# A change to a kernel

A Trainium2 kernel in raw Bass. Each change is traced through the code before it is run; then its result is given, and at the end why.

## The inputs

From the reference program:

~~~python
D_MODEL = 1024
BATCH = 1
SEQ = 256
DEPTH = 1
HEAD_DIM = 64
N_HEADS_FOX = 8
N_HEADS_MOBA = 8
FOX_WIDTH = N_HEADS_FOX * HEAD_DIM
MOBA_WIDTH = N_HEADS_MOBA * HEAD_DIM
MIX_WIDTH = FOX_WIDTH + MOBA_WIDTH
IN_WIDTH = 3 * FOX_WIDTH + 3 * MOBA_WIDTH + N_HEADS_FOX
Q_BLOCK = 128
MOBA_BLOCK = 256
MOBA_TOPK = 3
MOBA_Q_CHUNK = 64
NUM_BUCKETS = 32
MAX_DISTANCE = 128
N_EXPERTS = 32
TOP_K = 4
D_EXPERT = D_MODEL
SWIGLU_LIMIT = 7.0
SWIGLU_ALPHA = 1.702
EXPERT_ROW_BLOCK = 128
RMS_EPS = 1e-6
D_FF = 2816
F_GROUPS = 4
F_GROUP_CH = 128
F_WIDTH = F_GROUPS * F_GROUP_CH
DA_HEADS = 4
DA_HEAD_DIM = 64
DA_V_DIM = 2 * DA_HEAD_DIM
QK_WIDTH = DA_HEADS * 2 * DA_HEAD_DIM
V_WIDTH = DA_HEADS * DA_V_DIM
GATE_WIDTH = 2 * D_MODEL
IN_WIDTH_2 = F_WIDTH + 2 * QK_WIDTH + V_WIDTH + GATE_WIDTH
REL_BUCKETS = 32
REL_MAX_DIST = 128
NORM_EPS = 1e-6
SUBLN_EPS = 1e-5
_drawn_inputs = setup_inputs
def setup_inputs(seed=0):
    out = dict(first_inputs(seed))
    for name, value in second_inputs(seed + 1).items():
        if name != "x":
            out[name + "_2"] = value
    return out
def setup_inputs(seed=0):
    import zlib
    import numpy as np
    out = dict(_drawn_inputs(seed))
    spreads = {}
    factors = {'g_post_ffn': 3.39,
     'b_router': 2.841,
     'b_gate_up': 8.0,
     'b_down': 8.0,
     'ffn1_norm_2': 6.884,
     'mix_norm_2': 4.402,
     'lambda_q2_2': 37.52,
     'lambda_k2_2': 200.0,
     'subln_g_2': 179.325,
     'ffn2_norm_2': 29.562,
     'final_norm_2': 22.516,
     'rel_bias_2': 7.101,
     'lambda_k1_2': 4.118}
    for name, (base, spread) in spreads.items():
        noise = np.random.default_rng([zlib.crc32(name.encode()), seed]).standard_normal(out[name].shape)
        drawn = base * np.exp(spread * noise) if base else spread * noise
        out[name] = jnp.asarray(drawn.astype(out[name].dtype))
    for name, factor in factors.items():
        out[name] = (out[name] * factor).astype(out[name].dtype)
    return out
~~~

## The kernel

This version passes the check below. Parts that the changes do not touch are left out, as marked.

~~~python
import math
from contextlib import ExitStack
import concourse.bass as bass
import numpy as np
from concourse import mybir
F32 = mybir.dt.float32
F32R = mybir.dt.float32r
I32 = mybir.dt.int32
U32 = mybir.dt.uint32
ALU = mybir.AluOpType
ACT = mybir.ActivationFunctionType
AX = mybir.AxisListType.X
# ... lines 13 to 72 left out
def two_blocks(nc, a, const1, const2, out):
    with ExitStack() as ctx:
# ... lines 75 to 351 left out
        mv = mark()
        PIECESV = len(pieces)
# ... lines 354 to 358 left out
        HALF_GATES = mv[0] + KT
# ... lines 360 to 417 left out
        def last_piece(u):
            return next(n for n in (PIECES0, wo1_done, PIECESV, PIECES1, len(pieces)) if u["pieces"][-1] < n) - 1
# ... lines 420 to 600 left out
        def _(act):
# ... lines 602 to 616 left out
            def split_until(p):
                while split[0] <= p:
                    q = split[0]
                    if q in (0, 2):
                        act.wait_ge(sem("win_half" if q else "win_quarter"), 16)
                    elif q == 4 or pieces[q][0] != pieces[q - 1][0]:
                        slab_wait(act, pieces[q][0])
                    if q >= 4:
                        act.wait_ge(sem("piece_mm"), q - 3)
                    w, high, _ = piece_views(q)
                    f(high, w).then_inc(sem("split_high"), 1)
                    split[0] += 1
# ... lines 629 to 634 left out
            def copy_units(u0, u1):
                waiting = None
                for u in units[u0:u1]:
                    split_until(min(u["pieces"][-1] + 3, last_piece(u)))
                    if u["op"] in SUMMED:
                        act.wait_ge(*u["ready"])
                        f(second_of(u), PS[:, u["i"] % 4, T:2 * T]).then_inc(sem("unit_second"), 1)
                        if waiting is not None:
                            finish(waiting)
                        waiting = u
                        continue
                    if waiting is not None:
                        finish(waiting)
                        waiting = None
                    if u["eng"] != "A":
                        continue
                    src = PS[:, u["i"] % 4, 0:(T if u["kind"] == "T" else HALF)]
                    act.wait_ge(*u["ready"])
                    if u["op"] == "scale":
                        ins = nc.scalar.mul(u["dst"], src, DH ** -0.5)
                    else:
                        ins = f(u["dst"], src)
                    ins.then_inc(sem("unit_A"), 1)
                if waiting is not None:
                    finish(waiting)
            def norm(k, scale, bias):
                for tt in range(TT):
                    if k > 2 and tt and scale is not None:
                        split_until(split[0])
# ... lines 664 to 685 left out
            def norm_columns(k, scale, bias):
                if k >= 2:
                    split_until(split[0])
# ... lines 689 to 719 left out
            def post_norms_and_norm(scale, bias):
# ... lines 721 to 728 left out
                split_until(split[0])
# ... lines 730 to 733 left out
            split_until(1)
# ... lines 735 to 739 left out
            copy_units(m0[0], m0[0] + 6)
# ... lines 741 to 743 left out
            copy_units(m0[0] + 6, FORGET)
# ... lines 745 to 748 left out
            copy_units(FORGET, m1[0])
# ... lines 750 to 754 left out
            for p in range(NHEAD // 2 + 1):
# ... lines 756 to 778 left out
                if p in split_at:
                    split_until(PIECES0 + split_at[p])
            split_until(PIECES0 + 5)
# ... lines 782 to 784 left out
            split_until(wo1_done - 1)
            load_root()
            post_norm_and_norm(AB[:, 24:32], AB[:, 16:24])
            act.wait_ge(sem("router_part_mm"), 1)
            f(RPART, PS[:, 4, 0:T]).then_inc(sem("router_part"), 1)
            act.wait_ge(sem("router_max"), 1)
            for tt in range(TT):
                f(RT[:, tt, 16:20], RT[:, tt, 0:4], ACT.Exp, bias=RT[:, tt, 24:25],
                  accum_out=RT[:, tt, 25:26])
                f(RT[:, tt, 32:64], LG[:, tt, :], ACT.Exp, bias=RT[:, tt, 24:25]).then_inc(sem("router_exp"), 1)
            for h in range(2):
                act.wait_ge(sem("htok_mm"), 3 + h)
                f(XN[:, 1, h * HALF:(h + 1) * HALF], PS[:, 2 + h, :]).then_inc(sem("token_rows"), 1)
            act.wait_ge(sem("gates_mm"), 1)
            f(GTT, PS[:, 6, 0:T]).then_inc(sem("gates_sb"), 1)
            for s in ("sig", "sgt_sb", "y_A"):
                act.sem_inc(sem(s), 1)
            act.wait_ge(sem("counted"), 1)
            def gate(n, c):
                act.wait_ge(sem("gate_min"), n)
                act.wait_ge(sem("gated"), n - 1)
                f(SIG, GC, ACT.Sigmoid, scale=1.702).then_inc(sem("sig"), 1)
            def selections(b):
                def body(n, c):
                    act.wait_ge(sem("sgt_mm"), n)
                    f(SGT[b][c % INL], PS[:, ROW_BANK[c % INL], 0:T]).then_inc(sem("sgt_sb"), 1)
                return body
            def result(banks):
                def body(n, c):
                    act.wait_ge(sem("expert_down_mm"), n)
                    f(YS[c % INL], PS[:, banks[c % INL], :]).then_inc(sem("y_A"), 1)
                return body
            with act.Fori(0, NE // ACT_TURN) as i:
                for q in range(ACT_TURN):
                    e = i * ACT_TURN + q
                    n = load_count(act, e)
                    chunks(act, n, e, gate, [sem("sig")])
                    if q == 0:
                        chunks(act, n, e, result(EARLY_DOWN_BANK), [sem("y_A")])
                    chunks(act, n, e, selections(q % 2), [sem("sgt_sb")])
                    if q:
                        chunks(act, n, e, result(DOWN_BANK), [sem("y_A")])
            with crowded(act):
                to_spare(act, ("sig", "sgt_sb", "y_A"))
                with act.Fori(0, NE) as e:
                    for c in range(INL, NCH):
                        gate(spare(e, c), c)
                        selections(0)(spare(e, c), c)
                        result(DOWN_BANK)(spare(e, c), c)
                act.wait_ge(sem("combined"), spare(NE - 1, NCH - 1))
            load_root()
            act.wait_ge(sem("combined"), done(NE))
            post_norms_and_norm(VC[:, R_F1:R_F1 + 8], None)
            copy_units(m1[0], m2[0])
            split_until(down_done[0] - 1)
            load_root()
            norm(3, VC[:, R_MN:R_MN + 8], None)
            copy_units(m2[0], mv[0])
            act.wait_ge(sem("lam_dots"), 1)
            f(ST[0:1, 76:78], ST[0:1, 74:76], ACT.Exp).then_inc(sem("lam_exp"), 1)
            for g in range(4):
                if g:
                    split_until(PIECESV + g - 1)
                act.wait_ge(sem("four_mm"), g + 1)
                f(YT[:, g, :], PS[:, 6 + g % 2, 0:T]).then_inc(sem("four_sb"), 1)
            for t in range(8 + 2):
                if 2 <= t < 10:
                    s = t - 2
                    act.wait_ge(sem("diff_turned"), s + 1)
                    if s >= 2:
                        act.wait_ge(sem("diff_mixed"), s - 1)
                    f(PT2[:, s % 2, :], PS[:, 6 + s % 2, 0:T]).then_inc(sem("diff_turned_sb"), 1)
                if t < 8:
                    b = t % 3
                    act.wait_ge(sem("diff_max"), t + 1)
                    if t >= 3:
                        act.wait_ge(sem("diff_turned"), t - 2)
                    if t == 0:
                        act.wait_ge(sem("four_sb"), 4)
                        act.wait_ge(sem("four_mm"), 4)
                    for c in range(2):
                        ins = f(PD[b][:, c, :], PS[:, DIFF_BANKS[t % 2][c], 0:T], ACT.Exp,
# ... lines 867 to 872 stand in the diff
                f(area(11264 + s * P, P), PS[:, 4 + s // 4, (s % 4) * P:(s % 4 + 1) * P], ACT.Square,
                  accum_out=ST[:, 40 + s:41 + s]).then_inc(sem("sub_sums"), 1)
            act.wait_ge(sem("sub_scales"), 1)
            f(ST[:, 56:64], ST[:, 48:56], ACT.Sqrt).then_inc(sem("sub_sums"), 1)
            f(YTH, YT).then_inc(sem("fourier_high"), 1)
            copy_units(mv[0], HALF_GATES)
            act.wait_ge(sem("sub_turned"), 2)
            f(OTH[:, 2:4, :], PS[:, 7, :].rearrange("p (h t) -> p h t", h=2), scale=ST[:, 73:74]).then_inc(sem("sub_sb"), 1)
            copy_units(HALF_GATES, m3[0])
            for j in range(KT):
                split_until(branch_pieces[j] + 4)
                act.wait_ge(sem("merged"), j + 1)
                f(MH[:, j, :], MSUM[j % 2]).then_inc(sem("merged_high"), 1)
            split_until(wo_done - 1)
            load_root()
            norm(4, VC[:, R_F2:R_F2 + 8], None)
            copy_units(m3[0], m4[0])
            split_until(len(pieces) - 1)
            load_root()
            norm(5, None, None)
        @block.tensor
        def _(pe):
            mm = nc.tensor.matmul
            def three(out_, lhs, rhs, first, last, **kw):
                mm(out_, lhs[0], rhs[0], start=first, stop=False, **kw)
                mm(out_, lhs[0], rhs[1], start=False, stop=False, **kw)
                return mm(out_, lhs[1], rhs[0], start=False, stop=last, **kw)
            def pair(bank, high, low, k, first, last):
                mm(PS[:, bank, :].rearrange("p (a t) -> p a t", a=2), high, HT_PAIR[:, :, k, :], start=first, stop=False,
                   skip_group_check=True)
                return mm(PS[:, bank, 0:T], low, HT_PAIR[:, 0, k, :], start=False, stop=last, skip_group_check=True)
            def keep_on(n, bank):
                for _ in range(n):
                    mm(PS[:, bank, HALF - P:HALF], ident, ident, start=True, stop=True, skip_group_check=True)
            def tok_rows(p, tt, parts, kt0, bank, first, last):
                _, high, low = piece_views(p)
                t0 = slice(tt * P, (tt + 1) * P)
                for k in range(2):
                    ins = three(PS[:, bank, :], [x[:, kt0 + k, t0] for x in parts], (high[:, k, :], low[:, k, :]),
                                first and k == 0, last and k == 1, skip_group_check=True)
                return ins
            def tok_piece(p, parts, kt0, bank_of, first, last):
                pe.wait_ge(sem("split_low"), p + 1)
                for tt in range(TT):
                    ins = tok_rows(p, tt, parts, kt0, bank_of(tt), first, last)
                ins.then_inc(sem("piece_mm"), 1)
            def sum_rows(todo, parts, last_kt, ready=None):
                for p, kt0, h in todo[:-4]:
                    if ready is not None:
                        pe.wait_ge(sem(ready), kt0 + 2)
                    tok_piece(p, parts, kt0, lambda tt: 4 + 2 * tt + h, kt0 == 0, kt0 == last_kt)
                done_behind = {0: 1, 1: 2, 3: 1}
                for tt in range(TT):
                    for n in (0, 2, 1, 3):
                        p, kt0, h = todo[-4:][n]
                        if tt == 0:
                            pe.wait_ge(sem("split_low"), p + 1)
                            if ready is not None:
                                pe.wait_ge(sem(ready), kt0 + 2)
                        ins = tok_rows(p, tt, parts, kt0, 4 + 2 * tt + h, kt0 == 0, kt0 == last_kt)
                        if tt == 1 and n in done_behind:
                            ins.then_inc(sem("piece_mm"), done_behind[n])
                        elif n >= 2:
                            ins.then_inc(sem("first_rows_mm"), 1)
            def unit_products(u0, u1, x, fresh=None):
                for u in units[u0:u1]:
                    new = fresh is not None and u["i"] - u0 < (1 if u["kind"] == "T" else 2)
                    if u["i"] >= 4:
                        prev = units[u["i"] - 4]
                        pe.wait_ge(sem("unit_" + prev["eng"]), prev["ordinal"])
                    if u["kind"] == "T":
                        p = u["pieces"][0]
                        pe.wait_ge(sem("split_low"), p + 1)
                        _, high, low = piece_views(p)
                        for k in range(KT):
                            if new and fresh == 0:
                                pe.wait_ge(sem("ht1_low"), k + 1)
                            elif new:
                                pe.wait_ge(sem("ht_low"), KT * (fresh - 2) + max(k + 1, 2))
                            if u["op"] in SUMMED:
# ... lines 953 to 1326 left out
            unit_products(m2[0], mv[0], (HTH, HTL), fresh=3)
# ... lines 1328 to 1345 left out
            pe.wait_ge(sem("unit_A"), mv[1])
            pe.wait_ge(sem("unit_D"), mv[2])
# ... lines 1348 to 1361 left out
            def first_gate(half):
                u = units[mv[0]]
# ... lines 1364 to 1371 left out
            assert units[mv[0]]["i"] % 4 in DIFF_BANKS[0]
# ... lines 1373 to 1395 left out
            unit_products(mv[0] + 1, HALF_GATES, (HTH, HTL))
# ... lines 1397 to 1404 left out
            unit_products(HALF_GATES, m3[0], (HTH, HTL))
# ... lines 1406 to 1424 left out
        def _(dve):
# ... lines 1426 to 1434 left out
            def split_until(p):
                while split[0] <= p:
                    q = split[0]
                    dve.wait_ge(sem("split_high"), q + 1)
                    if q >= 4:
                        dve.wait_ge(sem("piece_mm"), q - 3)
                    w, high, low = piece_views(q)
                    v.tensor_tensor(low, w, high, ALU.subtract).then_inc(sem("split_low"), 1)
                    split[0] += 1
# ... lines 1444 to 1458 left out
            def copy_units(u0, u1):
                waiting = None
                for u in units[u0:u1]:
                    if u["op"] != "mul" and waiting:
                        hidden_low(*waiting)
                        waiting = None
                    split_to, first = min(u["pieces"][-1] + 3, last_piece(u)), PS[:, u["i"] % 4, 0:T]
                    if u["op"] in SUMMED:
                        second = second_of(u)
                        dve.wait_ge(sem("unit_second"), u["second"])
                        if u["op"] == "mul":
                            link(v.tensor_tensor(second, first, second, ALU.add))
                            dve.wait_ge(sem("unit_curve"), u["gate"])
                            v.tensor_tensor(u["gate_tile"], second, u["gate_tile"], ALU.mult).then_inc(sem("unit_D"), 1)
                        else:
                            v.tensor_tensor(u["dst"], first, second, ALU.add).then_inc(sem("unit_D"), 1)
                        split_until(split_to)
                        if u["op"] == "mul":
                            if waiting:
                                hidden_low(*waiting)
                            waiting = (u["gate_tile"], u["dst"])
                        continue
                    split_until(split_to)
                    if u["eng"] != "D":
                        continue
                    src = PS[:, u["i"] % 4, 0:(T if u["kind"] == "T" else HALF)]
                    dve.wait_ge(*u["ready"])
                    if u["op"] == "scale":
                        ins = v.tensor_scalar(u["dst"], src, DH ** -0.5, None, ALU.mult)
                    else:
                        ins = v.tensor_copy(u["dst"], src)
                    ins.then_inc(sem("unit_D"), 1)
                if waiting:
                    hidden_low(*waiting)
# ... lines 1493 to 1513 left out
            def norm(k, scale, bias, add=None):
                for tt in range(TT):
                    if add is not None:
                        add(tt, 0)
                        if tt:
                            split_until(split[0])
# ... lines 1520 to 1522 left out
            def norm_columns(k, scale, bias):
                if k < 2:
                    dve.wait_ge(sem("ada_cols"), 1 if k == 0 else 4)
                if k >= 2:
                    split_until(split[0])
# ... lines 1528 to 1619 left out
            split_until(1)
# ... lines 1621 to 1625 left out
            copy_units(m0[0], m0[0] + 4)
# ... lines 1627 to 1630 left out
            copy_units(m0[0] + 4, m0[0] + 6)
            distances()
            copy_units(m0[0] + 6, FORGET)
# ... lines 1634 to 1644 left out
            copy_units(FORGET, FORGET_SUM - 4)
            dve.wait_ge(sem("opening_D"), 3)
            for u in range(FORGET_SUM - 4, FORGET_SUM):
                copy_units(u, u + 1)
# ... lines 1649 to 1654 left out
            for u in range(FORGET_SUM, m1[0] - 2):
                copy_units(u, u + 1)
                ada_terms(2, u - FORGET_SUM + 4, u - FORGET_SUM + 5)
            copy_units(m1[0] - 2, m1[0] - 1)
            ada_terms(3, 0, 3)
            copy_units(m1[0] - 1, m1[0])
# ... lines 1661 to 1666 left out
            for p in range(NHEAD // 2 + 1):
# ... lines 1668 to 1693 left out
                if p in split_at:
                    split_until(PIECES0 + split_at[p])
# ... lines 1696 to 1704 left out
            split_until(PIECES0 + 5)
# ... lines 1706 to 1708 left out
            split_until(wo1_done - 1)
# ... lines 1710 to 1817 left out
                    dve.wait_ge(sem("combined"), before(e))
                    chunks(dve, n, e, gates(e, q % 2), [sem("sel_gates")])
                    dve.wait_ge(sem("first_half_mm"), before(e))
                    expert_row(ESEL[(q + 1) % 2], e + 1)
                    dve.wait_ge(sem("xt_mm"), done(e))
                    n_next = load_count(dve, e + 1)
                    select(e + 1)
                    chunks(dve, n, e, products, [sem("gate_min"), sem("up_clip"), sem("gated"), sem("product"), sem("hid")])
                    chunks(dve, n_next, e + 1, spread((q + 1) % 2), [sem("xt_sb")])
                    for turn, k in BUCKETS_AT[q]:
                        dve.wait_ge(sem("pool_kept"), 2)
                        bias_bucket(i * DVE_TURN + turn, i * DVE_TURN + k)
            with crowded(dve):
                to_spare(dve, ("gate_min", "up_clip", "gated", "product", "hid", "sel_gates"))
                with dve.Fori(0, NE) as e:
                    for c in range(INL, NCH):
                        n = spare(e, c)
                        dve.wait_ge(sem("combined"), n - 1)
                        if c == INL:
                            expert_row(ESEL[0], e)
                        select_spare(e, c)
                        gates(e, 0)(n, c)
                        spread(0)(n, c)
                        products(n, c)
                dve.wait_ge(sem("combined"), spare(NE - 1, NCH - 1))
            dve.wait_ge(sem("gg_in_1"), 16)
            post_gains(1, GGF, 0)
            post_mean(1, 0)
            post_gains(1, GGF, 1)
            post_sum(1, 0)
            post_mean(1, 1)
            post_sum(1, 1)
            row_mean(2, 0)
            row_root(2, 0)
            scaled_rows(0)
            row_mean(2, 1)
            split_until(split[0])
            row_root(2, 1)
            scaled_rows(1)
            norm_columns(2, VC[:, R_F1:R_F1 + 8], None)
            for h in range(4):
                copy_units(m1[0] + 10 + h if h else m1[0], m1[0] + 11 + h)
                high, low = BIAS_PARTS
                link(v.tensor_copy(high[:, h], BIAS2[:, h]))
                ins = v.tensor_tensor(low[:, h], BIAS2[:, h], high[:, h], ALU.subtract)
            link(ins)
            v.tensor_copy(ID_R2, ident).then_inc(sem("diff_ready"), 1)
            copy_units(m1[0] + 14, m2[0])
            split_until(down_done[0] - 1)
            norm(3, VC[:, R_MN:R_MN + 8], None, add_result(0.5, 0, "piece_mm", down_done[0]))
            copy_units(m2[0], mv[0])
            dve.wait_ge(sem("four_in"), 96)
            for j in range(2):
                link(v.tensor_tensor(LAMR[:, 2 * j, :], LAMR[:, 2 * j, :], LAMR[:, 2 * j + 1, :], ALU.mult))
                ins = v.tensor_reduce(ST[0:1, 74 + j:75 + j], LAMR[:, 2 * j, :], AX, ALU.add)
            ins.then_inc(sem("lam_dots"), 1)
            dve.wait_ge(sem("lam_exp"), 1)
            link(v.tensor_tensor(ST[0:1, 78:79], ST[0:1, 76:77], ST[0:1, 77:78], ALU.subtract))
            v.tensor_scalar(ST[0:1, 79:80], ST[0:1, 78:79], -1.0, -LAMBDA_INIT, ALU.mult, ALU.add).then_inc(sem("diff_ready"), 1)
            for g in range(4):
                dve.wait_ge(sem("four_pos_mm"), g + 1)
                if g >= 2:
                    dve.wait_ge(sem("four_mm"), g - 1)
                v.tensor_copy(GF[g % 2], PS[:, 4 + g % 2, :]).then_inc(sem("four_pos_sb"), 1)
                if g:
                    split_until(PIECESV + g - 1)
            dve.wait_ge(sem("lam_mm"), 1)
            link(v.tensor_copy(ST[:, 72:73], PS[:, 7, 0:1]))
            for t in range(8 + 1):
                if t < 8:
                    b = t % 3
                    m = ST[:, 16 + 2 * b:18 + 2 * b]
                    dve.wait_ge(sem("diff_mm"), t + 1)
                    b0 = DIFF_BANKS[t % 2][0]
                    link(v.tensor_reduce(m, PS[:, b0:b0 + 2, 0:T], AX, ALU.max))
                    v.tensor_scalar(m, m, -1.0, None, ALU.mult).then_inc(sem("diff_max"), 1)
                if t >= 1:
                    s = t - 1
                    pr, r = PD[s % 3], ST[:, 28 + 2 * (s % 3):30 + 2 * (s % 3)]
                    dve.wait_ge(sem("diff_exp"), s + 1)
# ... lines 1898 to 1903 stand in the diff
            link(v.reciprocal(ST[:, 64:72], ST[:, 56:64]))
            for qt in range(TT):
                for h in range(4):
# ... lines 1907 to 1915 stand in the diff
            stt(OTL[:, 0:2, :], two_heads[0], ST[:, 73:74], OTH[:, 0:2, :], ALU.mult, ALU.subtract).then_inc(sem("sub_sb_D"), 1)
            dve.wait_ge(sem("sub_sb"), 1)
            stt(OTL[:, 2:4, :], two_heads[1], ST[:, 73:74], OTH[:, 2:4, :], ALU.mult, ALU.subtract).then_inc(sem("sub_sb_D"), 1)
            copy_units(HALF_GATES, m3[0])
            dve.wait_ge(sem("unit_curve"), curves_done)
            def merged_low(j):
                dve.wait_ge(sem("merged_high"), j + 1)
                v.tensor_tensor(ML[:, j, :], MSUM[j % 2], MH[:, j, :], ALU.subtract).then_inc(sem("merged_low"), 1)
            for j in range(KT):
                dve.wait_ge(sem("piece_mm"), branch_pieces[j] + 1)
                if j:
                    dve.wait_ge(sem("merged"), j)
                link(v.tensor_tensor(MG, PS[:, j % 4, :], SGB[:, j, :, :].rearrange("p a b -> p (a b)"), ALU.mult))
                v.tensor_tensor(MSUM[j % 2], MG[:, 0:T], MG[:, T:2 * T], ALU.add).then_inc(sem("merged"), 1)
                split_until(branch_pieces[j] + 4)
                if j:
                    merged_low(j - 1)
            merged_low(KT - 1)
            split_until(wo_done - 1)
            norm(4, VC[:, R_F2:R_F2 + 8], None, add_result(1.0, 1, "piece_mm", wo_done))
            copy_units(m3[0], m4[0])
            split_until(len(pieces) - 1)
            add = add_result(0.5, 2, "piece_mm", down_done[1])
            for tt in range(TT):
                for h in range(2):
                    add(tt, h)
                row_scale(5, tt)
                if tt == 0:
                    dve.wait_ge(sem("fnr_in"), 16)
                for h in range(2):
                    cols = slice(h * HALF, (h + 1) * HALF)
                    stt(XN[:, tt, cols], X[:, tt, cols], ST[:, 6 + tt:7 + tt], FNR[:, cols], ALU.mult,
                        ALU.mult).then_inc(sem("result_ready"), 1)
NAMES = ["x", "c", "w_ada", "b_ada", "g_pre_mix", "g_post_mix", "w_in", "b_forget", "rel_bias", "w_out", "g_pre_ffn",
         "g_post_ffn", "w_router", "b_router", "w_gate_up", "b_gate_up", "w_down", "b_down", "positions_2",
         "rel_bias_2", "ffn1_norm_2", "ffn1_wg_2", "ffn1_wu_2", "ffn1_wd_2", "mix_norm_2", "w_in_2", "lambda_q1_2",
         "lambda_k1_2", "lambda_q2_2", "lambda_k2_2", "subln_g_2", "w_fourier_out_2", "w_attn_out_2", "w_out_2",
         "ffn2_norm_2", "ffn2_wg_2", "ffn2_wu_2", "ffn2_wd_2", "final_norm_2"]
def kernel(**inputs):
    import concourse.bacc as bacc
    from concourse.bass_utils import run_bass_kernel_spmd
    nc = bacc.Bacc("TRN2", target_bir_lowering=False, num_devices=1, dynamic_dma_scratch_size=4096)
    arrays = {n: np.ascontiguousarray(inputs[n]) for n in NAMES}
    arrays["tables"], arrays["fourier_tables"] = tables()
    aps = {n: nc.dram_tensor("in_" + n, x.shape, mybir.dt.from_np(x.dtype), kind="ExternalInput").ap()
           for n, x in arrays.items()}
    out = nc.dram_tensor("out", (1, T, D), F32, kind="ExternalOutput").ap()
    two_blocks(nc, aps, aps["tables"], aps["fourier_tables"], out)
    r = run_bass_kernel_spmd(nc, [{"in_" + n: x for n, x in arrays.items()}], core_ids=[0])
    return r.results[0]["out"]
~~~

## The check

Each version is built for the chip and then run in the instruction-level simulator with its race detector on. The run must end, and the outputs must be finite and agree with the reference within bounds. A version can fail by a data race, a semaphore race, a deadlock, NaN or inf, wrong values, a read of memory that it has not written, or a refusal by the build. The simulator fills memory that was never written with NaN and refuses most reads of bytes that still belong to an earlier tile.

## Change 1, to the kernel above

~~~diff
--- before.py
+++ after.py
@@ -867,6 +867,8 @@
                                 bias=ST[:, 16 + 2 * b + c:17 + 2 * b + c],
                                 accum_out=ST[:, 22 + 2 * b + c:23 + 2 * b + c])
                     ins.then_inc(sem("diff_exp"), 1)
+                if t == 8:
+                    split_until(PIECESV + 3)
             load_root()
             act.wait_ge(sem("diff_mixed"), 8)
             for s in range(8):
@@ -1898,6 +1900,7 @@
                     link(v.reciprocal(r, ST[:, 22 + 2 * (s % 3):24 + 2 * (s % 3)]))
                     link(v.tensor_scalar(pr[:, 1, :], pr[:, 1, :], r[:, 1:2], ST[:, 72:73], ALU.mult, ALU.mult))
                     stt(pr[:, 0, :], pr[:, 0, :], r[:, 0:1], pr[:, 1, :], ALU.mult, ALU.add).then_inc(sem("diff_norm"), 1)
+            split_until(PIECESV + 3)
             dve.wait_ge(sem("sub_sums"), 8)
             v.tensor_scalar(ST[:, 48:56], ST[:, 40:48], 1.0 / P, 1e-5, ALU.mult, ALU.add).then_inc(sem("sub_scales"), 1)
             dve.wait_ge(sem("sub_sums"), 9)
@@ -1907,9 +1910,10 @@
                     ins = v.tensor_scalar(ON[:, qt, h, :], PS[:, 4 + qt, h * P:(h + 1) * P],
                                           ST[:, 64 + 4 * qt + h:65 + 4 * qt + h], None, ALU.mult)
                 ins.then_inc(sem("sub_scales"), 1)
+            copy_units(mv[0], mv[0] + 2)
             dve.wait_ge(sem("fourier_high"), 1)
             v.tensor_tensor(YTL, YT, YTH, ALU.subtract).then_inc(sem("fourier_low"), 1)
-            copy_units(mv[0], HALF_GATES)
+            copy_units(mv[0] + 2, HALF_GATES)
             dve.wait_ge(sem("sub_turned"), 1)
             two_heads = [PS[:, 6 + b, :].rearrange("p (h t) -> p h t", h=2) for b in range(2)]
             link(v.tensor_scalar(OTH[:, 0:2, :], two_heads[0], ST[:, 73:74], None, ALU.mult))
~~~

### Trace

1. Hunks in order. ACT diff loop: at `t == 8`, `split_until(PIECESV + 3)`, touching one piece's `high` view, `split_high`, and the waits on the slab and `piece_mm`. DVE after its diff loop: the same call, touching that piece's `low` view and `split_low`. DVE after the `ON` scaling: `copy_units(mv[0], mv[0] + 2)` now precedes the wait on `fourier_high` and the `YTL` subtraction. The rest of the range, from `mv[0] + 2`, stays behind them. Two units' PSUM banks, `dst` tiles and `unit_D` are touched.

2. How many pieces does the added ACT call split? The Fourier loop runs `split_until(PIECESV + g - 1)` for g=1,2,3, so `split[0]` ends at PIECESV+3. The new call runs one trip, q = PIECESV+3. DVE has the same g loop, and also makes one trip. Both engines split the same piece in the same order, so `split_high` and `split_low` keep one increment per piece.

3. Can q = PIECESV+3 be split this early without overwriting operands? Both engines wait `piece_mm >= q - 3`, which is PIECESV. That count says pieces 0 to PIECESV-1 are multiplied. Those belong to units before `mv[0]`, whose products PE issues in `unit_products(m2[0], mv[0], ...)`, ahead of the diff work; PE also waits `unit_A` and `unit_D` for them. The count therefore does not need any gate product. The view reused is guarded by the same wait as in every other trip. PE's product in turn waited `split_low`, so DVE's read of the older high part is covered too.

4. Does the ACT call close a cycle inside the diff loop? ACT at t=8 first waits `diff_turned >= 7` and `diff_mixed >= 5`, writes PT2 for s=6, then splits. All eight `diff_exp` increments were issued at t=0..7. DVE reaches its call after s=7, which needs `diff_exp >= 8`, already supplied. DVE then waits `split_high >= PIECESV+4`, supplied at ACT t=8. ACT t=9 needs `diff_turned >= 8`, which depends on DVE's eighth `diff_norm`, issued before DVE's new call. No edge goes back. The slab wait applies only if the slab changes at q. The loading queue is left out, so its conditions cannot be read here.

5. Who would otherwise have split this piece? ACT's `copy_units(mv[0], ...)` asks for `min(u["pieces"][-1] + 3, last_piece(u))`. If unit `mv[0]` owns the single piece PIECESV, that is PIECESV+3, which now falls through. The next unit asks for PIECESV+4 and waits `piece_mm >= PIECESV+1`, as before. The counters only move ahead; the PE waits `split_low >= p + 1` are monotone.

6. Does the moved `copy_units` deadlock against `fourier_high`? DVE would wait `unit_second` for `mv[0]`, supplied by ACT. ACT's order is squares, `sub_scales >= 1`, Sqrt, `f(YTH, YT)` with `fourier_high`, then `copy_units(mv[0], HALF_GATES)`. DVE gives `sub_scales` 1 before waiting for `sub_sums >= 9`, and gives the `ON` increments before the moved call. ACT needs nothing from the delayed `YTL`.

7. Does ACT need DVE within those two units? For `mv[0]` it writes the second half and leaves it waiting. For `mv[0]+1` it splits PIECESV+4, copies the second half, then finishes `mv[0]`, whose DVE addition is issued in the moved call. DVE's `split_until(PIECESV + 4)` follows its second addition, and ACT's high split preceded that unit's `unit_second`. This is the same interleaving as before.

8. Does PE need `fourier_low` before gate unit `mv[0]+1`? The printed PE order has `first_gate`, then `unit_products(mv[0] + 1, HALF_GATES, ...)`, then later lines. The wait on `fourier_low` is in left-out lines. The gates read HTH and HTL, not YTL, so their printed operands give no such need. Their splits are done through PIECESV+3, and later ones follow the usual chain.

9. Do the moved additions share a bank with another engine? ACT reads columns T:2T of the unit's bank and only then increments `unit_second`; DVE waits for it before reading 0:T. PE returns to that bank four units later, behind the `unit_D` ordinal. The `ON` reads use banks 4 and 5, outside `i % 4`. On bank collisions the Trainium skill's PSUM page requires separation by bank and quadrant; these waits give it.

10. Is `YTL` disturbed by its delay? It reads YT and YTH after the same `fourier_high` wait, and its increment still follows the write. The gate `dst` tiles would have to overlap YT or YTH to matter; their layout is left out. `unit_D` ordinals keep their order, since units 0 and 1 still precede unit 2.

11. Weighing: no cycle, reordered count or unguarded access appears in printed lines. The riskiest access is the early write of piece PIECESV+3's `high` view, closed by `act.wait_ge(sem("piece_mm"), q - 3)`. Left-out slab loading and tile overlaps remain as residual risk. The forecast is a pass.

Verdict before the run: it passes the check (chance of passing: 84 in 100).

### Result

The version passed the check.

## Why change 1 passed

A near version deadlocked:

~~~text
DeadlockException: Deadlock detected!
simulate(): machine quiescent with 29 timeline(s) still parked — deadlock:
  core 0 I-16300: parked on SemWait { wait: SyncWait { sync_type: semaphore, id: 203, ant_name: Some("unit_D"), wait_mode: sem_ge_imm, wait_value: Some(61), wait_reg: None }, receive_overhead_ns: 12 }
  core 0 I-21149: parked on SemWait { wait: SyncWait { sync_type: semaphore, id: 202, ant_name: Some("unit_second"), wait_mode: sem_ge_imm, wait_value: Some(45), wait_reg: None }, receive_overhead_ns: 7 }
[cut]
~~~

From that version to this one:

~~~diff
--- before.py
+++ after.py
@@ -1902,5 +1902,4 @@
                     stt(pr[:, 0, :], pr[:, 0, :], r[:, 0:1], pr[:, 1, :], ALU.mult, ALU.add).then_inc(sem("diff_norm"), 1)
             split_until(PIECESV + 3)
-            copy_units(mv[0], mv[0] + 1)
             dve.wait_ge(sem("sub_sums"), 8)
             v.tensor_scalar(ST[:, 48:56], ST[:, 40:48], 1.0 / P, 1e-5, ALU.mult, ALU.add).then_inc(sem("sub_scales"), 1)
@@ -1912,8 +1911,8 @@
                                           ST[:, 64 + 4 * qt + h:65 + 4 * qt + h], None, ALU.mult)
                 ins.then_inc(sem("sub_scales"), 1)
-            copy_units(mv[0] + 1, mv[0] + 4)
+            copy_units(mv[0], mv[0] + 2)
             dve.wait_ge(sem("fourier_high"), 1)
             v.tensor_tensor(YTL, YT, YTH, ALU.subtract).then_inc(sem("fourier_low"), 1)
-            copy_units(mv[0] + 4, HALF_GATES)
+            copy_units(mv[0] + 2, HALF_GATES)
             dve.wait_ge(sem("sub_turned"), 1)
             two_heads = [PS[:, 6 + b, :].rearrange("p (h t) -> p h t", h=2) for b in range(2)]
~~~

The fragile point is where DVE first consumes a gate unit. `copy_units(mv[0], mv[0] + 2)` blocks on `unit_second`, which ACT raises only inside its own `copy_units(mv[0], HALF_GATES)`. ACT gets there after `act.wait_ge(sem("sub_scales"), 1)` and the `ON`-side Sqrt. The line that keeps this right is DVE's `v.tensor_scalar(ST[:, 48:56], ...).then_inc(sem("sub_scales"), 1)`, issued before the moved call. The other order, `fourier_high`, is also safe: ACT raises it before its gate copies and needs no `YTL`.

The near version put `copy_units(mv[0], mv[0] + 1)` ahead of that `tensor_scalar`. DVE then waited for `unit_second`, ACT waited for `sub_scales`, and neither moved. The message shows I-21149 parked on `unit_second` >= 45. That is likely DVE at unit `mv[0]`. I-16300, on `unit_D` >= 61, is likely an instruction waiting for the unit that DVE never summed. ACT's own parked wait is in the cut part. The rule comes from the code: each engine executes its waits in program order, so a wait must not precede the increment that its supplier needs. Removing the early call and starting at `mv[0]` after the `ON` scaling breaks the cycle.

On a chip. No chip run of this version is shown, and a pass in the simulator leaves that open.

The trace in hindsight. The forecast was right. Step 6 decided it: it orders ACT's `sub_scales` wait, Sqrt, `fourier_high` and gate copies against DVE's increments, the cycle that the near version closed. Step 7 supports it for the second unit. One sentence in step 3 is too wide: pieces 0 to PIECESV-1 also include those of earlier `unit_products` calls and of the row sums, such as the ones before `wo1_done`, not only those of `unit_products(m2[0], mv[0], ...)`. Its conclusion stands, since PE finishes all of them without a gate product. Recounted: three Fourier splits leave `split[0]` at PIECESV+3, the added call makes one trip waiting for `piece_mm` PIECESV, and t=8 waits for `diff_turned` 7 and `diff_mixed` 5. Step 5 assumed one piece per gate unit. Steps 4, 8 and 10 left slab loading, the `fourier_low` wait and tile overlap open, and step 7 leaned on the left-out `finish`. The pass settles those doubts for the simulator only.

To carry over. When a consumer block is hoisted on one engine, list the increments that this engine issues after the new position, and check that the engine supplying the block's waits needs none of them first.
